# A change to a kernel

A Trainium2 kernel in raw Bass. Each change is traced through the code before it is run; then its result is given, and at the end why.

## The inputs

From the reference program:

~~~python
D_MODEL = 1024
BATCH = 1
SEQ = 256
DEPTH = 1
DEC_BATCH = 8
DEC_SEQ = 1
PAST_LEN = 2048
PAGE_SIZE = 128
MIX_W = D_MODEL
CONV_W = MIX_W // 2
CONV_GROUPS = 4
CONV_K = 3
RET_W = MIX_W // 2
RET_HEADS = 4
RET_HD = RET_W // RET_HEADS
RET_CHUNK = 128
ROPE_BASE = 10000.0
PROJ_W = 3 * CONV_W + 4 * RET_W
N_EXPERTS = 32
TOP_K = 4
D_FF = D_MODEL
SWIGLU_LIMIT = 7.0
SWIGLU_ALPHA = 1.702
EXPERT_BLOCK = 128
RMS_EPS = 1e-6
GN_EPS = 1e-5
kernel_name = "hymba_conv_retention_moe_step"
_drawn_inputs = setup_inputs
def setup_inputs(seed: int = 0) -> dict:
    key = jax.random.key(seed)
    ks = jax.random.split(key, 20)
    f32 = jnp.float32
    nrm = lambda k, s, sc: jax.random.normal(k, s, f32) * sc
    return {
        "x_prompt": nrm(ks[0], (BATCH, SEQ, D_MODEL), 1.0),
        "x_sample": nrm(ks[1], (DEC_BATCH, DEC_SEQ, D_MODEL), 1.0),
        "state_conv": nrm(ks[2], (DEPTH, DEC_BATCH, CONV_K - 1, CONV_W), 1.0),
        "state_ret": nrm(ks[3], (DEPTH, DEC_BATCH, RET_HEADS, RET_HD, RET_HD), 0.5),
        "norm_mix": 1.0 + nrm(ks[4], (DEPTH, D_MODEL), 0.02),
        "w_in": nrm(ks[5], (DEPTH, D_MODEL, PROJ_W), D_MODEL ** -0.5),
        "conv_w": nrm(ks[6], (DEPTH, CONV_K, CONV_W), CONV_K ** -0.5),
        "ret_norm": 1.0 + nrm(ks[7], (DEPTH, RET_W), 0.02),
        "w_out": nrm(ks[8], (DEPTH, MIX_W, D_MODEL), MIX_W ** -0.5),
        "norm_ffn": 1.0 + nrm(ks[9], (DEPTH, D_MODEL), 0.02),
        "w_router": nrm(ks[10], (DEPTH, D_MODEL, N_EXPERTS), D_MODEL ** -0.5),
        "b_router": nrm(ks[11], (DEPTH, N_EXPERTS), 0.01),
        "w_up": nrm(ks[12], (DEPTH, N_EXPERTS, D_MODEL, 2 * D_FF), D_MODEL ** -0.5),
        "b_up": nrm(ks[13], (DEPTH, N_EXPERTS, 2 * D_FF), 0.01),
        "w_down": nrm(ks[14], (DEPTH, N_EXPERTS, D_FF, D_MODEL), D_FF ** -0.5),
        "b_down": nrm(ks[15], (DEPTH, N_EXPERTS, D_MODEL), 0.01),
        "norm_final": 1.0 + nrm(ks[16], (D_MODEL,), 0.02),
    }
def setup_inputs(seed=0):
    import zlib
    import numpy as np
    out = dict(_drawn_inputs(seed))
    spreads = {}
    factors = {'ret_norm': 4.154, 'b_router': 2.799, 'b_up': 8.0, 'b_down': 22.117, 'norm_final': 8.176}
    for name, (base, spread) in spreads.items():
        noise = np.random.default_rng([zlib.crc32(name.encode()), seed]).standard_normal(out[name].shape)
        drawn = base * np.exp(spread * noise) if base else spread * noise
        out[name] = __import__('jax').numpy.asarray(drawn.astype(out[name].dtype))
    for name, factor in factors.items():
        out[name] = (out[name] * factor).astype(out[name].dtype)
    return out
~~~

## The kernel

This version passes the check below. Parts that the changes do not touch are left out, as marked.

~~~python
from contextlib import ExitStack
import concourse.bass as bass
from concourse import mybir
F32 = mybir.dt.float32
F32R = mybir.dt.float32r
I32 = mybir.dt.int32
U32 = mybir.dt.uint32
ALU = mybir.AluOpType
ACT = mybir.ActivationFunctionType
AX = mybir.AxisListType
P = 128
D = 1024
SEQ = 256
NS = 8
T = SEQ + NS
CT = 3
CONV_W = 512
HEADS = 4
HD = 128
CHUNK = 128
PROJ = 7 * 512
E = 32
TOP = 4
FF = 1024
KT = D // P
CAP = 64
OVER = -(-T // CAP)
LIMIT = 7.0
ALPHA = 1.702
RMS_EPS = 1e-6
GN_EPS = 1e-5
W = 256
UC = 4
DC = 2
CPR = UC + DC
FIRST = CPR
RING = 9
TOK = [(0, 128), (128, 128), (256, NS)]
XC, GB, GC, Q, K, V, G = range(7)
ORDER = [K, Q, V, GC, XC, G, GB]
def hybrid_layer(nc, x_prompt, x_sample, state_conv, state_ret, norm_mix, w_in, conv_w, ret_norm, w_out,
                 norm_ffn, w_router, b_router, w_up, b_up, w_down, b_down, norm_final,
                 c_square, c_rope, c_xi, c_route, c_slots, gammas,
                 y_prompt, y_sample, conv_prompt, ret_prompt, conv_sample, ret_sample):
    w_up_v = w_up[0].rearrange("e (c p k) n -> e c p (k n)", p=P, k=2)
    w_down_v = w_down[0].rearrange("e (c p k) n -> e c p (k n)", p=P, k=4)
    with ExitStack() as top:
        def make(ctx):
            def sb(name, shape, dt=F32):
                return ctx.enter_context(nc.sbuf_tensor(name, shape, dt))
            return sb
        def sem(name):
            return top.enter_context(nc.semaphore(name))
        sb = make(top)
        ring_a = sb("ring_a", [P, FIRST, 4 * FF])
        ident = sb("ident", [P, P])
        slots = sb("slots", [P, P])
        minus_half = sb("minus_half", [P, 1])
        x_tok = sb("x_tok", [P, CT, D])
        h_tok = sb("h_tok", [P, CT, D])
        vec = sb("vec", [P, 104])
        pick = sb("pick", [P, CT, CAP])
        rankm = sb("rankm", [P, CT, E])
        gates = sb("gates", [P, CT, E])
        bias_up = sb("bias_up", [P, E, 2, KT])
        counts = sb("counts", [P, E], I32)
        most = sb("most", [P, 1], I32)
        bank = top.enter_context(nc.psum_tensor("bank", [P, 8, 512], F32))
        landed = [sem(f"landed{s}") for s in range(RING)]
        slots_in = sem("slots_in")
        pick_ready = sem("pick_ready")
        out_done = sem("out_done")
        stream = [("u", 0, j) for j in range(UC)]
        for n in range(1, E):
            stream += [("u", n, j) for j in range(UC)] + [("d", n - 1, i) for i in range(DC)]
        stream += [("d", E - 1, i) for i in range(DC)]
        place = {chunk: s for s, chunk in enumerate(stream)}
        def chunk_src(chunk):
            kind, e, j = chunk
            return w_up_v[e, j] if kind == "u" else w_down_v[e, j]
        def last_src(p, c):
            return w_down[0, E - 1, c * 4 * P:(c + 1) * 4 * P, p * 512:(p + 1) * 512].rearrange("(p k) n -> p k n", k=4)
        with ExitStack() as ph:
            sb = make(ph)
            w_ring = sb("w_ring", [P, 2, KT, W])
            xnt = sb("xnt", [P, KT, T])
            mix_in = sb("mix_in", [P, KT, T])
            kr = sb("kr", [P, HEADS, T])
            qr = sb("qr", [P, HEADS, T])
            vt = sb("vt", [P, HEADS, T])
            sg = sb("sg", [P, HEADS, T])
            tmp = sb("tmp", [P, HEADS, T])
            square = sb("square", [P, 7, P])
            rope = sb("rope", [P, 2, T])
            xi = sb("xi", [P, HEADS, CHUNK])
            zeta = sb("zeta", [P, HEADS])
            route = sb("route", [P, E + CT + 33])
            rows = sb("rows", [P, P])
            u_pad = sb("u_pad", [P, HEADS, SEQ + 2])
            packed = sb("packed", [P, 3, NS * HEADS])
            u_s = sb("u_s", [P, HEADS, NS])
            k_tok = sb("k_tok", [P, 2, HEADS, HD])
            v_tok = sb("v_tok", [P, 2, HEADS, HD])
            small = sb("small", [P, 16])
            state = ring_a[:, 5, :].rearrange("p (d e) -> p d e", e=HD)
            outer = ring_a[:, 4, :].rearrange("p (d e) -> p d e", e=HD)
            sample32 = h_tok[0:HEADS * NS, 0, 0:3 * HD].rearrange("p (a d) -> p a d", a=3)
            k_part = h_tok[:, 1, 0:32]
            q_part = h_tok[:, 1, 32:64]
            v_part = h_tok[:, 1, 64:64 + HD]
            o_part = h_tok[:, 1, 192:192 + HD]
            scores = h_tok[:, 2, :].rearrange("p (c h n) -> p c h n", c=2, h=HEADS)
            q_xi = h_tok[:, 0, 512:1024].rearrange("p (h n) -> p h n", h=HEADS)
            state1 = h_tok[:, 1, 512:1024].rearrange("p (h n) -> p h n", h=HEADS)
            g_pairs = k_tok[0:4, 0, 0:2, :].rearrange("p h e -> p (h e)")
            nc_t = sb("nc_t", [P, HEADS, 2 + NS])
            nc_rows = v_tok[0:2 + NS, 0, :, :].rearrange("p h e -> p (h e)")
            w_rt = sb("w_rt", [P, KT, E])
            b_rt = sb("b_rt", [P, E])
            UPPER, MEAN, ONES, DECAY = 0, 1, 2, 3
            TOKEN_BANK = ((2, 3, 4), (5, 6, 4))
            decay = square[:, DECAY:DECAY + HEADS, :]
            x_in = [sem(f"x_in{c}") for c in range(CT)]
            const_in = sem("const_in")
# ... lines 125 to 129 left out
            v_chain = sem("v_chain")
# ... lines 131 to 166 left out
            wo_psum = sem("wo_psum")
# ... lines 168 to 174 left out
            mask_ready = sem("mask_ready")
            rank_psum = sem("rank_psum")
            bu_in = sem("bu_in")
            bu_psum = sem("bu_psum")
            bu_ready = sem("bu_ready")
            x_zero = sem("x_zero")
            xc_used = sem("xc_used")
            gated = sem("gated")
            w_rt_ready = sem("w_rt_ready")
            small_zero = sem("small_zero")
            logits_read = sem("logits_read")
            lg_copied = sem("lg_copied")
            scale_ready = sem("scale_ready")
# ... lines 188 to 197 left out
            ONEH = CT * TOP * E
# ... lines 199 to 207 left out
            def mix_src(j):
                if j < 2 * len(ORDER):
                    at = ORDER[j // 2] * 512 + j % 2 * W
                    return w_in_v[:, :, at:at + W]
                j -= 2 * len(ORDER)
                return w_out_v[:, :, j * W:(j + 1) * W]
            def store_states(sp):
                sp.wait_ge(s2_ready, 1)
                sp.dma_start(ret_prompt[0, 0].rearrange("h d e -> d h e"), state1).then_inc(state1_out, 16)
                sp.wait_ge(snew, 1)
                sp.dma_start(ret_sample[0].rearrange("b h (x d) e -> (b h x) d e", x=4), state).then_inc(state_out, 16)
                sp.wait_ge(ncv_rows, 1)
                sp.dma_start(conv_prompt[0, 0], nc_rows[0:2, :]).then_inc(out_done, 16)
                sp.dma_start(conv_sample[0, :, 1, :], nc_rows[2:2 + NS, :]).then_inc(out_done, 16)
            @block.sync
            def _(sp):
                sp.dma_start(x_tok[:, 0, :], x_prompt[0, 0:P]).then_inc(x_in[0], 16)
                sp.dma_start(ident[:], c_square[:, 0, :]).then_inc(ident_in, 16)
                sp.dma_start(x_tok[:, 1, :], x_prompt[0, P:SEQ]).then_inc(x_in[1], 16)
                sp.wait_ge(x_zero, 1)
                sp.dma_start(x_tok[0:NS, 2, :], x_sample.rearrange("b s d -> (b s) d")).then_inc(x_in[2], 16)
                sp.dma_start(rows[0:8, :], norm_mix.rearrange("a (k p) -> (a k) p", p=P)).then_inc(rows_in, 16)
                sp.dma_start(rows[8:12, :], ret_norm.rearrange("a (k p) -> (a k) p", p=P)).then_inc(rows_in, 16)
                sp.dma_start(rows[12:24, :], conv_w[0].rearrange("j (m p) -> (j m) p", p=P)).then_inc(rows_in, 16)
                sp.dma_start(rows[24:88, :], state_conv[0].rearrange("b j (m p) -> (b j m) p", p=P)).then_inc(rows_in, 16)
                sp.dma_start(rows[88:96, :], norm_ffn.rearrange("a (k p) -> (a k) p", p=P)).then_inc(rows_in, 16)
                sp.dma_start(g_pairs, norm_ffn[0].rearrange("(c n) -> c n", c=4)).then_inc(rows_in, 16)
                sp.dma_start(square[:], c_square[:, 1:8, :]).then_inc(const_in, 16)
                sp.dma_start(rope[:], c_rope).then_inc(const_in, 16)
                sp.dma_start(xi[:], c_xi[:, 0:HEADS, :]).then_inc(const_in, 16)
                sp.dma_start(zeta[:], c_xi[:, HEADS, 0:HEADS]).then_inc(const_in, 16)
                sp.dma_start(route[:], c_route).then_inc(const_in, 16)
                for j in range(2):
                    sp.dma_start(w_ring[:, j], mix_src(j)).then_inc(win[j], 16)
                sp.dma_start(slots[:], c_slots).then_inc(slots_in, 16)
                sp.dma_start(state, state_ret[0].rearrange("b h (x d) e -> (b h x) d e", x=4)).then_inc(state_in, 16)
                sp.dma_start(w_rt[:], w_router[0].rearrange("(k p) e -> p k e", p=P)).then_inc(misc_in, 16)
                sp.dma_start(b_rt[:], b_router.partition_broadcast(P)[:, 0, :]).then_inc(misc_in, 16)
                sp.dma_start(b_up_sb, b_up[0]).then_inc(bu_in, 16)
                sp.dma_start(conv_sample[0, :, 0, :], state_conv[0, :, 1, :]).then_inc(out_done, 16)
                for j in range(2, 2 * len(ORDER) + 4):
                    if j < 2 * len(ORDER) + 2:
                        sp.wait_ge(proj_psum, 2 * (j - 1))
                    else:
                        sp.wait_ge(wo_psum, 2 * (j - 2 * len(ORDER) - 1))
                    sp.dma_start(w_ring[:, j % 2], mix_src(j)).then_inc(win[j % 2], 16)
                    if j >= 5:
                        k = (j - 5) // 2
                        if j == 11:
                            sp.wait_ge(bu_psum, 1)
                        elif j == 13:
                            sp.wait_ge(summed, 5)
                        elif j == 15:
                            store_states(sp)
                        if j % 2 and k < 5:
                            sp.dma_start(ring_a[:, k, :], chunk_src(stream[k])).then_inc(landed[k], 16)
                        elif j == 16:
                            sp.wait_ge(state_out, 16)
                            sp.dma_start(ring_a[:, 5, :], chunk_src(stream[5])).then_inc(landed[5], 16)
                sp.wait_ge(state1_out, 16)
            @block.gpsimd
            def _(pool):
                pool.memset(x_tok[:, 2, :], 0.0).then_inc(x_zero, 1)
                pool.memset(minus_half[:], -0.5).then_inc(g_chain, 1)
                chain = [1]
                def root(out, in_, eps, n):
                    chain[0] += 1
                    pool.tensor_scalar(out, in_, eps, None, ALU.add).then_inc(g_chain, 1)
                    pool.wait_ge(g_chain, chain[0])
                    return pool.tensor_tensor(out, out, minus_half[0:n].broadcast_to(list(out.shape)), ALU.pow)
                def scale(summed, at):
                    for c, (t0, n) in enumerate(TOK):
                        pool.wait_ge(summed, c + 1)
                        root(small[0:n, at + 3 + c:at + 4 + c], small[0:n, at + c:at + c + 1], RMS_EPS, n).then_inc(scale_ready, 1)
                scale(ssq_done, 0)
                pool.wait_ge(ssq2, 2 * CT)
                chain[0] += 1
                pool.tensor_tensor(small[:, 9:12], small[:, 6:9], small[:, 9:12], ALU.add).then_inc(g_chain, 1)
                pool.wait_ge(g_chain, chain[0])
                root(small[:, 9:12], small[:, 9:12], RMS_EPS, P).then_inc(scale_ready, 1)
            @block.tensor
            def _(pe):
                def turn(out, in_, n):
                    return pe.transpose(out, in_, ident[0:n, 0:n])
# ... lines 292 to 323 left out
                def run(j):
                    for _ in project(j):
                        pass
# ... lines 327 to 453 left out
            def _(act):
                chain = [0]
                def link(ins):
                    chain[0] += 1
                    ins.then_inc(a_chain, 1)
                    act.wait_ge(a_chain, chain[0])
# ... lines 460 to 474 left out
                def out(j, dst, fn=ACT.Copy):
                    for m in range(4):
                        act.wait_ge(proj_psum, 4 * j + m + 1)
                        nc.scalar.activation(dst[:, m, :], bank[:, m, 0:T], fn).then_inc(proj_out, 1)
# ... lines 479 to 514 left out
                def squares(half):
                    for c, (t0, n) in enumerate(TOK):
                        act.wait_ge(ht_psum1, 3 * (4 * half + 3) + c + 1)
                        i = CT * half + c
                        if i:
                            act.wait_ge(ssq2, i)
                        at = (6, 9)[half] + c
                        nc.scalar.activation(junk[0:n, 0:2, :], bank[0:n, TOKEN_BANK[half][c], :]
                                             .rearrange("p (a b) -> p a b", a=2), ACT.Square, scale=D ** -0.5,
                                             accum_out=small[0:n, at:at + 1]).then_inc(ssq2, 1)
                for m in range(KT):
                    act.wait_ge(wo_psum, m + 1)
                    nc.scalar.activation(xnt[:, m, :], bank[:, m % 2, 0:T], ACT.Copy).then_inc(wo_out, 1)
                    if m == 0:
                        act.wait_ge(small_zero, 1)
                    if m == 4:
                        squares(0)
                act.wait_ge(lg_psum, KT)
                nc.scalar.activation(lg_rows, bank[0:E, 7, 0:T], ACT.Copy).then_inc(lg_copied, 1)
                squares(1)
                act.wait_ge(top_ready, 1)
                nc.scalar.activation(gate, gate, ACT.Exp).then_inc(exp_ready, 1)
                act.wait_ge(scale_ready, CT + 1)
                for c, (t0, n) in enumerate(TOK):
                    act.wait_ge(h_ready, CT + c + 1)
                    nc.scalar.activation(x_tok[0:n, c, :], h_tok[0:n, c, :], ACT.Copy, scale=small[0:n, 9 + c:10 + c])
            @block.vector
            def _(dve):
                chain = [0]
                def link(ins):
                    chain[0] += 1
                    ins.then_inc(v_chain, 1)
                    dve.wait_ge(v_chain, chain[0])
                tt, ts, stt = nc.vector.tensor_tensor, nc.vector.tensor_scalar, nc.vector.scalar_tensor_tensor
                nc.vector.memset(small[:, 14:15], GN_EPS).then_inc(eps_ready, 1)
                nc.vector.memset(small[:, 6:12], 0.0).then_inc(small_zero, 1)
                for c, (t0, n) in enumerate(TOK):
                    dve.wait_ge(scale_ready, c + 1)
                    ts(h_tok[0:n, c, :], x_tok[0:n, c, :], small[0:n, 3 + c:4 + c], None, ALU.mult).then_inc(x_scaled, 1)
                dve.wait_ge(const_in, 16 * 5)
                dve.wait_ge(vec_ready, 1)
# ... lines 556 to 645 left out
                def gate_conv(m):
                    dve.wait_ge(proj_psum, 24 + m + 1)
                    tt(mix_in[:, m, :], mix_in[:, m, :], bank[:, m, 0:T], ALU.mult).then_inc(gated, 1)
# ... lines 649 to 682 left out
                top = top8[:, :, 0:TOP]
                tt(gate, top, top8[:, :, 0:1].broadcast_to([P, CT, TOP]), ALU.subtract).then_inc(top_ready, 1)
                dve.wait_ge(v_chain, chain[0])
                link(nc.vector.tensor_copy(idxf, idx8[:, :, 0:TOP]))
                iota = route[:, 0:E]
# ... lines 688 to 695 left out
                link(nc.vector.reciprocal(gsum, gsum))
                link(tt(gate, gate, gsum.rearrange("p (c a) -> p c a", a=1).broadcast_to([P, CT, TOP]), ALU.mult))
                dve.wait_ge(rank_psum, 1)
                link(stt(out=rankm[:], in0=bank[:, 3, 0:CT * E].rearrange("p (c e) -> p c e", c=CT), scalar=1.0,
                         in1=mask, op0=ALU.add, op1=ALU.mult))
                link(ts(rankm[:], rankm[:], -1.0, None, ALU.add))
                dve.wait_ge(slots_in, 16)
                tt(pick[:], slots[:, 0:CAP].rearrange("p (a s) -> p a s", a=1).broadcast_to([P, CT, CAP]),
                   rankm[:, :, 0:1].broadcast_to([P, CT, CAP]), ALU.is_equal).then_inc(pick_ready, 1)
                dve.wait_ge(rank_psum, 2)
                link(nc.vector.tensor_copy(counts[:], bank[:, 4, 0:E]))
                link(nc.vector.tensor_reduce(most[:], counts[:], AX.X, ALU.max))
                link(tt(prod.rearrange("p c k e -> p (c k) e"), onehot.rearrange("p c k e -> p (c k) e"),
                        gate.rearrange("p c (k a) -> p (c k) a", a=1).broadcast_to(each), ALU.mult))
                link(nc.vector.tensor_reduce(gates[:], prod.rearrange("p c k e -> p c e k"), AX.X, ALU.add))
        with ExitStack() as ph:
            sb = make(ph)
            ring_b = sb("ring_b", [P, RING - FIRST, 4 * FF])
            xg = sb("xg", [P, 512])
            xs = sb("xs", [P, 2, KT, CAP])
            h_rows = sb("h_rows", [P, FF])
            hb = sb("hb", [P, 2, KT, CAP])
            sig = sb("sig", [P, KT, CAP])
            av = sb("av", [P, KT, CAP])
            y_rows = sb("y_rows", [P, 512])
            gated_pick = sb("gated_pick", [P, CT, P])
            spread = sb("spread", [P, 2, T])
            gt = sb("gt", [E, T])
            b_down_sb = sb("b_down_sb", [E, D])
            g_fin = sb("g_fin", [P, D])
            st = sb("st", [P, 16])
            weighted = [h_rows[:, 0:512], h_rows[:, 512:1024], xg[0:NS, :]]
            mm_done = sem("mm_done")
            xg_psum = sem("xg_psum")
            xg_copied = sem("xg_copied")
            xt_psum = sem("xt_psum")
            xs_ready = sem("xs_ready")
            marked = sem("marked")
            marks_gated = sem("marks_gated")
# ... lines 735 to 752 left out
            bd_in = sem("bd_in")
# ... lines 754 to 766 left out
            H, Y, X, HT, C = 0, 2, 3, 4, 6
            YL, CL = (Y, H), (C, HT)
            SUMS = CT * (E + 2)
            LAST = E * CPR
            def ring(s):
                r = s % RING
                return ring_a[:, r, :] if r < FIRST else ring_b[:, r - FIRST, :]
            def ups_done(n):
                return place["u", n, UC - 1] + 1 if isinstance(n, int) else LAST + UC + (n - E) * CPR
            def downs_done(n):
                return place["d", n, DC - 1] + 1 if isinstance(n, int) else LAST + CPR + (n - E) * CPR
            def landings(r):
                return 16 * len(range(r, LAST, RING)) + 16 * (r in (place["d", E - 1, p] % RING for p in range(2)))
            def greatest_load(eng):
                return eng.value_load(most[0:1, 0:1], min_val=0, max_val=T)
# ... lines 782 to 797 left out
            def _(sp):
                for s in range(FIRST, LAST):
                    if s >= RING:
                        sp.wait_ge(mm_done, s - RING + 1)
                    if s >= LAST - 2:
                        for c in range(2):
                            sp.dma_start(ring(s)[:, c * 2 * FF:(c + 1) * 2 * FF].rearrange("p (k n) -> p k n", k=4),
                                         last_src(s - LAST + 2, c)).then_inc(landed[s % RING], 16)
                        continue
                    sp.dma_start(ring(s), chunk_src(stream[s])).then_inc(landed[s % RING], 16)
                    if s == FIRST:
                        sp.dma_start(b_down_sb[:], b_down[0]).then_inc(bd_in, 16)
                    if s == 2 * RING:
                        sp.dma_start(g_fin[:], norm_final.rearrange("(a d) -> a d", a=1)
                                     .partition_broadcast(P)[:, 0, :]).then_inc(gf_in, 16)
                def overflow(e, k):
                    sp.wait_ge(mm_done, k * CPR + LAST)
                    for j in range(CPR):
                        sp.dma_start(ring(j), w_up_v[e, j] if j < UC else w_down_v[e, j - UC]).then_inc(landed[j], 16)
                each_overflow(sp, greatest_load(sp), overflow)
                for c in range(2):
                    sp.wait_ge(fin_ready, c + 1)
                    sp.wait_ge(fin_rows, c + 1)
                    sp.dma_start(y_prompt[0, c * P:(c + 1) * P, :], h_tok[:, c, :]).then_inc(stored, 16)
                sp.wait_ge(fin_ready, 3)
                sp.wait_ge(fin_rows, 3)
                sp.dma_start(y_sample.rearrange("b s d -> (b s) d"), h_tok[0:NS, 2, :]).then_inc(stored, 16)
                sp.wait_ge(stored, 48)
                sp.wait_ge(out_done, 16 * 3)
            @block.gpsimd
            def _(pool):
                for c, (t0, n) in enumerate(TOK):
                    if c == 0:
                        pool.wait_ge(fin_eps, 1)
                    pool.wait_ge(fin_ssq, c + 1)
                    pool.tensor_tensor(st[0:n, 6 + c:7 + c], st[0:n, c:c + 1], st[0:n, 3 + c:4 + c], ALU.add).then_inc(fin_chain, 1)
                    pool.wait_ge(fin_chain, c + 1)
                    pool.tensor_tensor(st[0:n, 6 + c:7 + c], st[0:n, 6 + c:7 + c], minus_half[0:n], ALU.pow).then_inc(fin_scale, 1)
            @block.tensor
            def _(pe):
                def gather(n):
                    pe.wait_ge(pick_ready, n + 1)
                    if not isinstance(n, int):
                        pe.wait_ge(spread_copied, n)
                    elif n >= 3:
                        pe.wait_ge(spread_copied, n - 2)
                    elif n:
                        pe.wait_ge(xs_ready, n)
                    for c in range(CT):
                        for half in range(2):
                            mm = pe.matmul(bank[half * CAP:(half + 1) * CAP, X, :].rearrange("q (c k p) -> q c p k", c=2, k=2),
                                           pick[:, c, :],
                                           x_tok[:, c, half * 512:(half + 1) * 512], start=(c == 0), stop=(c == CT - 1))
                    mm.then_inc(xg_psum, 1)
                def turn_x(n):
                    pe.wait_ge(xg_copied, n + 1)
                    for j in range(4):
                        mm = pe.transpose(bank[:, X, j * P:(j + 1) * P], xg[:, j * P:(j + 1) * P], ident[:])
                    mm.then_inc(xt_psum, 1)
                def turn_marks(n, gathered):
                    pe.wait_ge(marks_gated, n + 1)
                    pe.wait_ge(xs_ready, gathered)
                    if not (isinstance(n, int) and n == 0):
                        pe.wait_ge(spread_copied, n)
                    for c, (t0, m) in enumerate(TOK):
                        mm = pe.transpose(bank[:, X, t0:t0 + m], gated_pick[0:m, c, :], ident[0:m, 0:m])
                    mm.then_inc(spread_psum, 1)
                def up(n, j, src):
                    x = xs[:, n % 2 if isinstance(n, int) else 0, j, :]
                    for b in range(2):
                        for half in range(2):
                            mm = pe.matmul(bank[half * CAP:(half + 1) * CAP, H + b, :].rearrange("q (k p) -> q p k", k=4), x,
                                           src[:, half * FF + b * 512:half * FF + (b + 1) * 512],
                                           start=(j == 0), stop=(j == KT - 1))
                    return mm
                def turn_h(n):
                    pe.wait_ge(h_copied, 2 * n + 2)
                    if not (isinstance(n, int) and n == 0):
                        pe.wait_ge(biased, n)
                    for j in range(KT):
                        mm = pe.transpose(bank[:, HT + j // 4, j % 4 * P:(j % 4 + 1) * P], h_rows[:, j * P:(j + 1) * P],
                                          ident[:])
                    mm.then_inc(ht_psum, 1)
                def down(i, src):
                    for k in range(2):
                        for half in range(2):
                            mm = pe.matmul(bank[half * CAP:(half + 1) * CAP, Y, :], av[:, 2 * i + k, :],
                                           src[:, k * D + half * 512:k * D + (half + 1) * 512],
                                           start=(i == 0 and k == 0), stop=(i == KT // 2 - 1 and k == 1))
                    return mm
                def part(s, j):
                    return ring(s)[:, j % 2 * 2 * FF:(j % 2 + 1) * 2 * FF]
# ... lines 890 to 907 left out
                def down_last(p, j, src):
                    for half in range(2):
                        mm = pe.matmul(bank[half * CAP:(half + 1) * CAP, YL[p], 0:256], av[:, j, :],
                                       src[:, j * 512 + half * 256:j * 512 + (half + 1) * 256],
                                       start=(j == 0), stop=(j == KT - 1))
                    return mm
# ... lines 914 to 926 left out
                def bias(c):
                    t0, m = TOK[c]
                    if c == 0:
                        pe.wait_ge(gt_ready, 1)
                        pe.wait_ge(bd_in, 16)
                    else:
                        pe.wait_ge(comb_added, c)
                    for half in range(2):
                        mm = pe.matmul(bank[0:m, C + half, :], gt[:, t0:t0 + m], b_down_sb[:, half * 512:(half + 1) * 512],
                                       start=True, stop=True)
                    mm.then_inc(comb_psum, 1)
# ... lines 938 to 1025 left out
            def _(act):
                def gather_out(n):
                    act.wait_ge(xg_psum, n + 1)
                    if not (isinstance(n, int) and n == 0):
                        act.wait_ge(xt_psum, n)
                    nc.scalar.activation(xg[:], bank[:, X, :], ACT.Copy).then_inc(xg_copied, 1)
                def spread_out(n):
                    act.wait_ge(spread_psum, n + 1)
                    if not (isinstance(n, int) and n < 2):
                        act.wait_ge(comb_psum, CT * n if isinstance(n, int) else 2 * CT + CT * n)
                    nc.scalar.activation(spread[:, n % 2 if isinstance(n, int) else 0, :], bank[:, X, 0:T],
                                         ACT.Copy).then_inc(spread_copied, 1)
                def h_out(n):
                    act.wait_ge(mm_done, ups_done(n))
                    if not (isinstance(n, int) and n == 0):
                        act.wait_ge(ht_psum, n)
                    for b in range(2):
                        nc.scalar.activation(h_rows[:, b * 512:(b + 1) * 512], bank[:, H + b, :],
                                             ACT.Copy).then_inc(h_copied, 1)
                def sigmoid(n):
                    act.wait_ge(clamped, n + 1)
                    if not (isinstance(n, int) and n == 0):
                        act.wait_ge(act_ready, n)
                    nc.scalar.activation(sig[:], hb[:, 0], ACT.Sigmoid, scale=ALPHA).then_inc(sig_ready, 1)
                def y_out(n):
                    act.wait_ge(mm_done, downs_done(n))
                    act.wait_ge(comb_psum, CT + CT * n if isinstance(n, int) else 2 * CT + CT * n)
                    nc.scalar.activation(y_rows[:], bank[:, Y, :], ACT.Copy).then_inc(y_copied, 1)
                def y_out_last(p):
                    act.wait_ge(mm_done, place["d", E - 1, p] + 1)
                    if p == 0:
                        act.wait_ge(comb_psum, CT * E)
                    nc.scalar.activation(y_rows[:, p * 256:(p + 1) * 256], bank[:, YL[p], 0:256],
                                         ACT.Copy).then_inc(y_copied, 1)
                def square_part(p, c, done):
                    n = TOK[c][1]
                    nc.scalar.activation(sig[0:n].rearrange("p j s -> p (j s)"), h_tok[0:n, c, p * 512:(p + 1) * 512],
                                         ACT.Square, scale=D ** -0.5,
                                         accum_out=st[0:n, 3 * p + c:3 * p + c + 1]).then_inc(done, 1)
                gather_out(0)
                for n in range(E):
                    if n >= 2:
                        y_out(n - 2)
                    if n >= 1:
                        sigmoid(n - 1)
                    if n < E - 1:
                        gather_out(n + 1)
                    if n == 0:
                        act.wait_ge(gt_psum, 1)
                        nc.scalar.activation(gt[:], bank[0:E, C, 0:T], ACT.Copy).then_inc(gt_ready, 1)
                    else:
                        spread_out(n - 1)
# ... lines 1078 to 1090 left out
                def overflow(e, k):
                    n = k + E
                    gather_out(n)
                    spread_out(n)
                    h_out(n)
                    sigmoid(n)
                    y_out(n)
                def part_again(k):
                    for c in range(CT):
                        act.wait_ge(comb_added, k * CT + SUMS - CT + c + 1)
                        act.wait_ge(fin_part, CT)
                        if c:
                            act.wait_ge(fin_redone, c)
                        square_part(0, c, fin_redone)
                    act.wait_ge(fin_redone, CT)
                    act.wait_ge(weighed_again, 1)
# ... lines 1107 to 1113 left out
                for c in range(CT):
# ... lines 1115 to 1117 left out
                    nc.scalar.activation(h_tok[0:n, c, 0:512], weighted[c], ACT.Copy,
                                         scale=st[0:n, 6 + c:7 + c]).then_inc(fin_rows, 1)
            @block.vector
            def _(dve):
                tt, ts, stt = nc.vector.tensor_tensor, nc.vector.tensor_scalar, nc.vector.scalar_tensor_tensor
                def at(e):
                    return slice(e, e + 1) if isinstance(e, int) else bass.ds(e, 1)
                def mark(n, e):
                    dve.wait_ge(xg_psum, n)
                    tt(pick[:], slots[:, 0:CAP].rearrange("p (a s) -> p a s", a=1).broadcast_to([P, CT, CAP]),
                       rankm[:, :, e].broadcast_to([P, CT, CAP]), ALU.is_equal).then_inc(pick_ready, 1)
                def mark_gates(n, e):
                    if not (isinstance(n, int) and n == 0):
                        dve.wait_ge(spread_psum, n)
                    tt(gated_pick[:], slots[:].rearrange("p (a s) -> p a s", a=1).broadcast_to([P, CT, P]),
                       rankm[:, :, e].broadcast_to([P, CT, P]), ALU.is_equal).then_inc(marked, 1)
                    dve.wait_ge(marked, n + 1)
                    tt(gated_pick[:], gated_pick[:], gates[:, :, e].broadcast_to([P, CT, P]),
                       ALU.mult).then_inc(marks_gated, 1)
                def x_out(n):
                    dve.wait_ge(xt_psum, n + 1)
                    if not (isinstance(n, int) and n < 2):
                        dve.wait_ge(mm_done, ups_done(n - 2) if isinstance(n, int) else LAST)
                    tt(xs[:, n % 2 if isinstance(n, int) else 0].rearrange("p (h j) s -> p j h s", h=2),
                       bank[:, X, :].rearrange("p (j h s) -> p j h s", j=4, h=2),
                       vec[:, 96:104].rearrange("p (h j a) -> p j h a", h=2, a=1).broadcast_to([P, 4, 2, CAP]),
                       ALU.mult).then_inc(xs_ready, 1)
                def bias_clamp(n, e):
                    dve.wait_ge(ht_psum, n + 1)
                    if not (isinstance(n, int) and n == 0):
                        dve.wait_ge(act_ready, n)
                    tt(hb[:].rearrange("p h j s -> p j h s"),
                       bank[:, HT:HT + 2, :].rearrange("p a (j h s) -> p (a j) h s", h=2, s=CAP),
                       bias_up[:, e, :, :].rearrange("p a h j -> p j h a").broadcast_to([P, KT, 2, CAP]),
                       ALU.add).then_inc(biased, 1)
                    dve.wait_ge(biased, n + 1)
                    ts(hb[:, 0], hb[:, 0], LIMIT, None, ALU.min).then_inc(clamped, 1)
                    ts(hb[:, 1], hb[:, 1], LIMIT, -LIMIT, ALU.min, ALU.max).then_inc(lin_ready, 1)
                def activate(n, used):
                    dve.wait_ge(clamped, n + 1)
                    dve.wait_ge(lin_ready, n + 1)
                    stt(out=hb[:, 1], in0=hb[:, 1], scalar=1.0, in1=hb[:, 0],
                        op0=ALU.add, op1=ALU.mult).then_inc(lin_used, 1)
                    dve.wait_ge(lin_used, n + 1)
                    dve.wait_ge(sig_ready, n + 1)
                    if used is not None:
                        dve.wait_ge(mm_done, used)
                    tt(av[:], sig[:], hb[:, 1], ALU.mult).then_inc(act_ready, 1)
                def add(q, c):
                    t0, m = TOK[c]
                    dve.wait_ge(comb_psum, q + 1)
                    if not (isinstance(q, int) and q < CT):
                        dve.wait_ge(comb_added, q - CT + 1)
                    rows = h_tok[0:m, c, :].rearrange("p (a b) -> p a b", a=2)
                    tt(rows, rows, bank[0:m, C:C + 2, :], ALU.add).then_inc(comb_added, 1)
                nc.vector.memset(st[:], 0.0)
                x_out(0)
                for n in range(E):
                    if n >= 1:
                        bias_clamp(n - 1, at(n - 1))
                    if n < E - 1:
                        mark(n + 1, at(n + 1))
                    if n >= 1:
                        activate(n - 1, None if n < 2 else downs_done(n - 2))
                        mark_gates(n - 1, at(n - 1))
                        add(CT * (n - 1), 0)
                    if n < E - 1:
                        x_out(n + 1)
                    if n >= 1:
# ... lines 1187 to 1194 left out
                def add_last(p, c):
                    m = TOK[c][1]
                    i = CT * p + c
                    dve.wait_ge(comb_psum, CT * E + i + 1)
                    dve.wait_ge(comb_added, CT * (E - 1) + c + 1)
                    rows = h_tok[0:m, c, p * 512:(p + 1) * 512].rearrange("p (a b) -> p a b", a=2)
                    tt(rows, rows, bank[0:m, CL[i % 2]:CL[i % 2] + 2, 0:256], ALU.add).then_inc(comb_added, 1)
                def weigh(c):
                    m = TOK[c][1]
                    return tt(weighted[c], h_tok[0:m, c, 0:512], g_fin[0:m, 0:512], ALU.mult)
# ... lines 1205 to 1212 left out
                def next_ranks(r):
                    ts(rankm[:], rankm[:], -float(CAP), None, ALU.add).then_inc(ranks_moved, 1)
                    dve.wait_ge(ranks_moved, r)
                    dve.sem_inc(dve_passed, 1)
                def overflow(e, k):
                    n = k + E
                    mark(n, at(e))
                    mark_gates(n, at(e))
                    x_out(n)
                    bias_clamp(n, at(e))
                    activate(n, None)
                    for c in range(CT):
                        add(2 * CT + CT * n + c, c)
                def weigh_again(k):
                    dve.wait_ge(comb_added, k * CT + SUMS)
                    for c in range(CT):
                        ins = weigh(c)
                    ins.then_inc(weighed_again, 1)
                    dve.wait_ge(weighed_again, 1)
                    dve.wait_ge(fin_redone, CT)
# ... lines 1233 to 1239 left out
def shape_constants():
# ... lines 1241 to 1255 left out
    half = HD // 2
# ... lines 1257 to 1259 left out
    rope = np.zeros((P, 2, T), f)
# ... lines 1261 to 1269 left out
    slots = np.tile(np.arange(P, dtype=f) % CAP, (P, 1))
    gammas = [(float(np.exp(lg[h])), float(np.exp(lg[h] * f(CHUNK)))) for h in range(HEADS)]
    return {"c_square": sq, "c_rope": rope, "c_xi": xi, "c_route": route, "c_slots": slots}, gammas
_INS = ["x_prompt", "x_sample", "state_conv", "state_ret", "norm_mix", "w_in", "conv_w", "ret_norm", "w_out",
        "norm_ffn", "w_router", "b_router", "w_up", "b_up", "w_down", "b_down", "norm_final"]
_OUTS = [(1, SEQ, D), (NS, 1, D), (1, 1, 2, CONV_W), (1, 1, HEADS, HD, HD), (1, NS, 2, CONV_W),
         (1, NS, HEADS, HD, HD)]
def build(nc, inputs):
    import numpy as np
    consts, gammas = shape_constants()
    arrays, args = {}, []
    for name, a in [(n, inputs[n]) for n in _INS] + list(consts.items()):
        a = np.ascontiguousarray(a)
        arrays[f"in_{name}"] = a
        args.append(nc.dram_tensor(f"in_{name}", a.shape, mybir.dt.from_np(a.dtype), kind="ExternalInput").ap())
    outs = [nc.dram_tensor(f"out_{i}", shape, F32, kind="ExternalOutput").ap() for i, shape in enumerate(_OUTS)]
    hybrid_layer(nc, *args, gammas, *outs)
    return arrays
def kernel(**inputs):
    import concourse.bacc as _bacc
    from concourse.bass_utils import run_bass_kernel_spmd as _run
    nc = _bacc.Bacc("TRN2", target_bir_lowering=False, num_devices=1)
    arrays = build(nc, inputs)
    r = _run(nc, [arrays], core_ids=[0])
    return tuple(r.results[0][f"out_{i}"] for i in range(len(_OUTS)))
~~~

## The check

Each version is built for the chip and then run in the instruction-level simulator with its race detector on. The run must end, and the outputs must be finite and agree with the reference within bounds. A version can fail by a data race, a semaphore race, a deadlock, NaN or inf, wrong values, a read of memory that it has not written, or a refusal by the build. The simulator fills memory that was never written with NaN and refuses most reads of bytes that still belong to an earlier tile.

## Change 1, to the kernel above

~~~diff
--- before.py
+++ after.py
@@ -2,7 +2,7 @@
 import concourse.bass as bass
 from concourse import mybir
 F32 = mybir.dt.float32
-F32R = mybir.dt.float32r
+BF16 = mybir.dt.bfloat16
 I32 = mybir.dt.int32
 U32 = mybir.dt.uint32
 ALU = mybir.AluOpType
@@ -42,6 +42,7 @@
                  norm_ffn, w_router, b_router, w_up, b_up, w_down, b_down, norm_final,
                  c_square, c_rope, c_xi, c_route, c_slots, gammas,
                  y_prompt, y_sample, conv_prompt, ret_prompt, conv_sample, ret_sample):
+    import numpy as np
     w_up_v = w_up[0].rearrange("e (c p k) n -> e c p (k n)", p=P, k=2)
     w_down_v = w_down[0].rearrange("e (c p k) n -> e c p (k n)", p=P, k=4)
     with ExitStack() as top:
@@ -53,6 +54,7 @@
             return top.enter_context(nc.semaphore(name))
         sb = make(top)
         ring_a = sb("ring_a", [P, FIRST, 4 * FF])
+        ring_b = sb("ring_b", [P, RING - FIRST, 4 * FF])
         ident = sb("ident", [P, P])
         slots = sb("slots", [P, P])
         minus_half = sb("minus_half", [P, 1])
@@ -60,12 +62,18 @@
         h_tok = sb("h_tok", [P, CT, D])
         vec = sb("vec", [P, 104])
         pick = sb("pick", [P, CT, CAP])
+        pick_b = sb("pick_b", [P, CT, CAP], BF16)
+        xn_s = sb("xn_s", [P, D], BF16)
         rankm = sb("rankm", [P, CT, E])
         gates = sb("gates", [P, CT, E])
         bias_up = sb("bias_up", [P, E, 2, KT])
         counts = sb("counts", [P, E], I32)
         most = sb("most", [P, 1], I32)
         bank = top.enter_context(nc.psum_tensor("bank", [P, 8, 512], F32))
+        xn = ring_b[:, 2, 0:CT * D].rearrange("p (c d) -> p c d", c=CT)
+        xn_p = x_tok[:].rearrange("p c d -> p (c d)").bitcast(BF16).rearrange("p (c a d) -> p c a d", c=2, a=3)
+        def piece(c, a):
+            return xn_p[:, c, a, :] if c < 2 else xn_s[32 * a:32 * a + NS, :]
         landed = [sem(f"landed{s}") for s in range(RING)]
         slots_in = sem("slots_in")
         pick_ready = sem("pick_ready")
@@ -82,16 +90,26 @@
             return w_down[0, E - 1, c * 4 * P:(c + 1) * 4 * P, p * 512:(p + 1) * 512].rearrange("(p k) n -> p k n", k=4)
         with ExitStack() as ph:
             sb = make(ph)
-            w_ring = sb("w_ring", [P, 2, KT, W])
-            xnt = sb("xnt", [P, KT, T])
-            mix_in = sb("mix_in", [P, KT, T])
-            kr = sb("kr", [P, HEADS, T])
+            carved = [0, 0]
+            def carve(pair, *shape):
+                size = int(np.prod(shape))
+                view = ring_b[:, pair, carved[pair]:carved[pair] + size]
+                carved[pair] += size
+                if len(shape) == 2:
+                    return view.rearrange("p (a b) -> p a b", a=shape[0])
+                return view.rearrange("p (a b c) -> p a b c", a=shape[0], b=shape[1])
+            w_ring = ring_b[:, 2, :].rearrange("p (s k w) -> p s k w", s=2, k=KT)
+            xnt = carve(0, KT, T)
+            kr = carve(0, HEADS, T)
+            rope = carve(0, 2, T)
+            w_rt = carve(0, KT, E)
+            mix_in = carve(1, KT, T)
+            v_tok = carve(1, 2, HEADS, HD)
+            square = carve(1, 7, P)
             qr = sb("qr", [P, HEADS, T])
             vt = sb("vt", [P, HEADS, T])
             sg = sb("sg", [P, HEADS, T])
             tmp = sb("tmp", [P, HEADS, T])
-            square = sb("square", [P, 7, P])
-            rope = sb("rope", [P, 2, T])
             xi = sb("xi", [P, HEADS, CHUNK])
             zeta = sb("zeta", [P, HEADS])
             route = sb("route", [P, E + CT + 33])
@@ -100,7 +118,6 @@
             packed = sb("packed", [P, 3, NS * HEADS])
             u_s = sb("u_s", [P, HEADS, NS])
             k_tok = sb("k_tok", [P, 2, HEADS, HD])
-            v_tok = sb("v_tok", [P, 2, HEADS, HD])
             small = sb("small", [P, 16])
             state = ring_a[:, 5, :].rearrange("p (d e) -> p d e", e=HD)
             outer = ring_a[:, 4, :].rearrange("p (d e) -> p d e", e=HD)
@@ -115,7 +132,6 @@
             g_pairs = k_tok[0:4, 0, 0:2, :].rearrange("p h e -> p (h e)")
             nc_t = sb("nc_t", [P, HEADS, 2 + NS])
             nc_rows = v_tok[0:2 + NS, 0, :, :].rearrange("p h e -> p (h e)")
-            w_rt = sb("w_rt", [P, KT, E])
             b_rt = sb("b_rt", [P, E])
             UPPER, MEAN, ONES, DECAY = 0, 1, 2, 3
             TOKEN_BANK = ((2, 3, 4), (5, 6, 4))
@@ -178,6 +194,8 @@
             bu_psum = sem("bu_psum")
             bu_ready = sem("bu_ready")
             x_zero = sem("x_zero")
+            xn_zero = sem("xn_zero")
+            xn_ready = sem("xn_ready")
             xc_used = sem("xc_used")
             gated = sem("gated")
             w_rt_ready = sem("w_rt_ready")
@@ -269,6 +287,7 @@
             def _(pool):
                 pool.memset(x_tok[:, 2, :], 0.0).then_inc(x_zero, 1)
                 pool.memset(minus_half[:], -0.5).then_inc(g_chain, 1)
+                pool.memset(xn_s[:], 0.0).then_inc(xn_zero, 1)
                 chain = [1]
                 def root(out, in_, eps, n):
                     chain[0] += 1
@@ -537,7 +556,14 @@
                 act.wait_ge(scale_ready, CT + 1)
                 for c, (t0, n) in enumerate(TOK):
                     act.wait_ge(h_ready, CT + c + 1)
-                    nc.scalar.activation(x_tok[0:n, c, :], h_tok[0:n, c, :], ACT.Copy, scale=small[0:n, 9 + c:10 + c])
+                    if c == 0:
+                        act.wait_ge(wo_psum, KT)
+                    nc.scalar.activation(xn[0:n, c, :], h_tok[0:n, c, :], ACT.Copy,
+                                         scale=small[0:n, 9 + c:10 + c]).then_inc(xn_ready, 1)
+                act.wait_ge(xn_zero, 1)
+                for c, (t0, n) in enumerate(TOK):
+                    act.wait_ge(xn_ready, c + 1)
+                    nc.scalar.activation(piece(c, 0)[0:n], xn[0:n, c, :], ACT.Copy)
             @block.vector
             def _(dve):
                 chain = [0]
@@ -702,6 +728,9 @@
                 dve.wait_ge(slots_in, 16)
                 tt(pick[:], slots[:, 0:CAP].rearrange("p (a s) -> p a s", a=1).broadcast_to([P, CT, CAP]),
                    rankm[:, :, 0:1].broadcast_to([P, CT, CAP]), ALU.is_equal).then_inc(pick_ready, 1)
+                dve.wait_ge(pick_ready, 1)
+                for a in (32, 64):
+                    nc.vector.tensor_copy(rankm[a:a + NS, 2, :], rankm[0:NS, 2, :])
                 dve.wait_ge(rank_psum, 2)
                 link(nc.vector.tensor_copy(counts[:], bank[:, 4, 0:E]))
                 link(nc.vector.tensor_reduce(most[:], counts[:], AX.X, ALU.max))
@@ -710,7 +739,6 @@
                 link(nc.vector.tensor_reduce(gates[:], prod.rearrange("p c k e -> p c e k"), AX.X, ALU.add))
         with ExitStack() as ph:
             sb = make(ph)
-            ring_b = sb("ring_b", [P, RING - FIRST, 4 * FF])
             xg = sb("xg", [P, 512])
             xs = sb("xs", [P, 2, KT, CAP])
             h_rows = sb("h_rows", [P, FF])
@@ -721,10 +749,14 @@
             gated_pick = sb("gated_pick", [P, CT, P])
             spread = sb("spread", [P, 2, T])
             gt = sb("gt", [E, T])
-            b_down_sb = sb("b_down_sb", [E, D])
             g_fin = sb("g_fin", [P, D])
+            b_down_sb = g_fin[0:E, :]
+            rest = [ring_b[:, 2, CT * D:4 * FF], h_rows[:], ring_b[:, 2, CT * D:4 * FF]]
             st = sb("st", [P, 16])
             weighted = [h_rows[:, 0:512], h_rows[:, 512:1024], xg[0:NS, :]]
+            rest_ready = [sem(f"rest_ready{c}") for c in range(CT)]
+            second = [sem(f"second{c}") for c in range(CT)]
+            split_done = sem("split_done")
             mm_done = sem("mm_done")
             xg_psum = sem("xg_psum")
             xg_copied = sem("xg_copied")
@@ -804,9 +836,12 @@
                             sp.dma_start(ring(s)[:, c * 2 * FF:(c + 1) * 2 * FF].rearrange("p (k n) -> p k n", k=4),
                                          last_src(s - LAST + 2, c)).then_inc(landed[s % RING], 16)
                         continue
+                    if s == RING - 1:
+                        sp.wait_ge(xg_psum, 2)
+                        sp.wait_ge(split_done, CT)
                     sp.dma_start(ring(s), chunk_src(stream[s])).then_inc(landed[s % RING], 16)
                     if s == FIRST:
-                        sp.dma_start(b_down_sb[:], b_down[0]).then_inc(bd_in, 16)
+                        sp.dma_start(b_down_sb, b_down[0]).then_inc(bd_in, 16)
                     if s == 2 * RING:
                         sp.dma_start(g_fin[:], norm_final.rearrange("(a d) -> a d", a=1)
                                      .partition_broadcast(P)[:, 0, :]).then_inc(gf_in, 16)
@@ -843,11 +878,18 @@
                         pe.wait_ge(spread_copied, n - 2)
                     elif n:
                         pe.wait_ge(xs_ready, n)
-                    for c in range(CT):
+                    if isinstance(n, int) and n < 2:
+                        parts = [(pick[0:m, c, :], xn[0:m, c, :]) for c, (t0, m) in enumerate(TOK)]
+                    else:
+                        if isinstance(n, int) and n == 2:
+                            pe.wait_ge(split_done, CT)
+                        parts = [(pick_b[:, c, :], xn_p[:, c, a, :]) for c in range(2) for a in range(3)]
+                        parts.append((pick_b[0:64 + NS, 2, :], xn_s[0:64 + NS, :]))
+                    for i, (marks, rows) in enumerate(parts):
                         for half in range(2):
                             mm = pe.matmul(bank[half * CAP:(half + 1) * CAP, X, :].rearrange("q (c k p) -> q c p k", c=2, k=2),
-                                           pick[:, c, :],
-                                           x_tok[:, c, half * 512:(half + 1) * 512], start=(c == 0), stop=(c == CT - 1))
+                                           marks, rows[:, half * 512:(half + 1) * 512], start=(i == 0),
+                                           stop=(i == len(parts) - 1))
                     mm.then_inc(xg_psum, 1)
                 def turn_x(n):
                     pe.wait_ge(xg_copied, n + 1)
@@ -1062,7 +1104,14 @@
                     nc.scalar.activation(sig[0:n].rearrange("p j s -> p (j s)"), h_tok[0:n, c, p * 512:(p + 1) * 512],
                                          ACT.Square, scale=D ** -0.5,
                                          accum_out=st[0:n, 3 * p + c:3 * p + c + 1]).then_inc(done, 1)
+                def second_piece(c):
+                    n = TOK[c][1]
+                    act.wait_ge(rest_ready[c], 1)
+                    nc.scalar.activation(piece(c, 1)[0:n], rest[c][0:n], ACT.Copy).then_inc(second[c], 1)
+                second_piece(0)
+                second_piece(1)
                 gather_out(0)
+                second_piece(2)
                 for n in range(E):
                     if n >= 2:
                         y_out(n - 2)
@@ -1124,7 +1173,8 @@
                     return slice(e, e + 1) if isinstance(e, int) else bass.ds(e, 1)
                 def mark(n, e):
                     dve.wait_ge(xg_psum, n)
-                    tt(pick[:], slots[:, 0:CAP].rearrange("p (a s) -> p a s", a=1).broadcast_to([P, CT, CAP]),
+                    marks = pick if isinstance(n, int) and n < 2 else pick_b
+                    tt(marks[:], slots[:, 0:CAP].rearrange("p (a s) -> p a s", a=1).broadcast_to([P, CT, CAP]),
                        rankm[:, :, e].broadcast_to([P, CT, CAP]), ALU.is_equal).then_inc(pick_ready, 1)
                 def mark_gates(n, e):
                     if not (isinstance(n, int) and n == 0):
@@ -1171,12 +1221,29 @@
                     rows = h_tok[0:m, c, :].rearrange("p (a b) -> p a b", a=2)
                     tt(rows, rows, bank[0:m, C:C + 2, :], ALU.add).then_inc(comb_added, 1)
                 nc.vector.memset(st[:], 0.0)
+                def remainder(c):
+                    n = TOK[c][1]
+                    if c == 2:
+                        dve.wait_ge(split_done, 1)
+                    tt(rest[c][0:n], xn[0:n, c, :], piece(c, 0)[0:n], ALU.subtract).then_inc(rest_ready[c], 1)
+                def third_piece(c):
+                    n = TOK[c][1]
+                    dve.wait_ge(rest_ready[c], 1)
+                    dve.wait_ge(second[c], 1)
+                    tt(piece(c, 2)[0:n], rest[c][0:n], piece(c, 1)[0:n], ALU.subtract).then_inc(split_done, 1)
+                remainder(0)
+                remainder(1)
+                third_piece(0)
+                third_piece(1)
                 x_out(0)
+                remainder(2)
                 for n in range(E):
                     if n >= 1:
                         bias_clamp(n - 1, at(n - 1))
                     if n < E - 1:
                         mark(n + 1, at(n + 1))
+                    if n == 0:
+                        third_piece(2)
                     if n >= 1:
                         activate(n - 1, None if n < 2 else downs_done(n - 2))
                         mark_gates(n - 1, at(n - 1))
~~~

### Trace

1. The hunks, in order.
- `F32R` becomes `BF16`; `import numpy as np` is added inside the function.
- `ring_b` [P,3,4096] moves to the outer stack. New: `pick_b`, `xn_s`, the views `xn` (`ring_b[:, 2, 0:3072]`) and `xn_p` (`x_tok` as bf16), and `piece(c, a)`.
- `w_ring, xnt, kr, rope, w_rt, mix_in, v_tok, square` become carvings of `ring_b`.
- Semaphores `xn_zero` and `xn_ready`; Pool clears `xn_s`.
- ACT writes `xn`, then the first bf16 pieces.
- DVE copies `rankm[0:8, 2]` to partitions 32 and 64.
- `b_down_sb` becomes `g_fin[0:E, :]`; `rest`, `rest_ready`, `second` and `split_done` are new.
- The SP load of slot 8 gets two waits.
- `gather` uses fp32 `xn` for n<2, then seven bf16 products.
- ACT gets `second_piece`; `mark` picks `pick` or `pick_b`; DVE gets `remainder` and `third_piece`.

2. Do the carvings fit 4096 words? Pair 0: 2112+1056+528+256 = 3952. Pair 1: 2112+1024+896 = 4032. `w_ring` is exactly 4096. `xn_p` holds 2·3·1024 = 6144 bf16, equal to 3072 words. All fit.

3. Space. The outer stack in bytes: 98304+49152+512+512+4+12288+12288+416+768+384+2048+384+384+2048+128+4 = 179624. Phase two adds 2048+4096+4096+4096+2048+2048+2048+1536+2112+1056+4096+64 = 29344, so 208968. The old phase two had the same without `pick_b` and `xn_s` (2432 less) but with a separate `b_down_sb` (4096 more): 210632, and that build fitted. Phase one's printed tensors come to 179624+28832 = 208456, also below 210632; any tensor in the omitted lines is unknown.

4. Does writing `xn` overrun `w_ring`? ACT has `act.wait_ge(wo_psum, KT)` before the first write. `wo_psum` at 8 means all w_out products, the last readers of `w_ring`, are done. Whether some scratch view in the omitted lines aliases `w_ring` cannot be seen.

5. Does a piece overwrite live `x_tok`? `piece(0, 0)` covers bytes 0..2047. It follows the loop that waited `h_ready` up to 6, so the residual sums have read every chunk. The fp32 read of each `xn[c]` waits `xn_ready` c+1. The clear of `xn_s` is awaited through `xn_zero`. These closings hold.

6. The rank copies: `nc.vector.tensor_copy(rankm[a:a + NS, 2, :], rankm[0:NS, 2, :])` has one input, at partition 0, and an output at 32 or 64. `rankm` was finished by a linked `ts`. Its `pick` reader is awaited by `pick_ready` 1. Later, `gated_pick` is transposed only over `0:m`, 8 rows for c=2, so the copies do not leak into the spread. `xn_s` is zero outside its three groups of eight, so the 72-row product adds only three pieces.

7. Startup order in phase two. ACT: second 0, second 1, `gather_out(0)`, second 2. DVE: remainder 0, remainder 1, third 0, third 1, `x_out(0)`, remainder 2, `mark(1)`, third 2.
Third 0 waits `second[0]`, which needs only remainder 0. `x_out(0)` needs `xt_psum` 1, hence `gather_out(0)`, which follows second 1 on ACT. Second 2 needs remainder 2, after `x_out(0)`. No cycle appears.

8. Is slot 8's load safe and live? It waits `xg_psum` 2 (both fp32 gathers done) and `split_done` 3 (all remainder readers done). Slot 8 is ("d",0,0), while expert 0's up chunks are slots 0..3 and expert 1's 4..7. `gather(1)` needs `pick_ready` 2 and `xs_ready` 1, neither of which needs slot 8.

9. Shared `rest`. `rest[0]` and `rest[2]` are the same words. `remainder(2)` waits `split_done` 1, raised by third 0, which had waited ACT's `second[0]`. `rest[1]` is `h_rows`; ACT's `h_out(0)` waits `mm_done` 4, which follows `xs_ready` 1, from `x_out(0)`, later than third 1 on DVE's FIFO queue. Ordered.

10. `g_fin` over `b_down_sb`. The overwrite at s=18 has waited `mm_done` 10, chunks 0..9, so expert 0's downs are done. `bias(0..2)` read `b_down_sb`; they come before combine 0. Whether PE issues `bias(2)` before the second down chunk of expert 0 lies in omitted lines, with the order of the `comb_added` waits. This stays open, a possible race only.

11. `gather` for n≥2: `pick_b` and `xn_p` are both bf16, with fp32 sums in PSUM. `pick_b` is first written by `mark(2)`, awaited by `pick_ready` 3; the pieces by `split_done` 3. `mark(3)` and the last, `mark(31)`, rewrite `pick_b` after `xg_psum` n. The overflow `mark` also chooses `pick_b`. Three 8-bit significands carry an fp32 value, so values are not in doubt.

12. Operand legality of the new Vector instructions, with partitions.
- `remainder(c)`: in0 `xn[0:n]` at 0, in1 `piece(c, 0)` at 0, for c=2 `xn_s[0:8]`. Equal.
- `third_piece(0)` and `(1)`: `rest` at 0, `xn_p[:, c, 1]` at 0. Equal.
- `third_piece(2)`: `tt(piece(c, 2)[0:n], rest[c][0:n], piece(c, 1)[0:n], ALU.subtract)`. Here in0 is `ring_b[0:8, 2, 3072:4096]`, starting at partition 0. in1 is `xn_s[32:40]`, starting at partition 32. Output starts at 64. Both inputs are in SBUF and neither is a scalar.
The Trainium skill, on the Vector engine, says that the compiler back end compares the start partitions of a `tensor_tensor`'s SBUF inputs and refuses the instruction with NCC_IBIR297 when they differ. It also describes a hang on the chip with such a pair. Nothing in the code moves either operand: `piece` fixes `32 * a`, and `rest[2]` has no partition offset. The instruction is emitted unconditionally at trip n=0.

13. Weighing. The ordering of the split, the slot 8 load and the aliases that can be seen hold. The `g_fin` alias is only possible as a fault, and would be met in simulation. The mismatched inputs of `third_piece(2)` are certain on every schedule and are met at the build, before any run. The forecast is a refusal by the build; the remaining doubt is whether the build used here applies that back-end rule.

Verdict before the run: the build refuses it (chance of passing: 15 in 100).

### Result

The version passed the check. It also gave the right result on a Trainium2 chip.

## Why change 1 passed

A near version failed with a data race:

~~~text
RaceCondition: Single-core race (core 0)
READ(rankm) without proper synchronization with prior op WRITE(rankm) which is DVE instruction #129, but this READ is only synchronized with DVE instructions through #128.
Prior Instruction I-1105 : DVE TensorCopy wait:S[v_chain]>=66 out=[dt.float32@rankm_set+3136:[[96, 8], [1, 32]]] in=[dt.float32@rankm_set+64:[[96, 8], [1, 32]]]  update:S[v_chain]++1
Current Instruction I-1108 : DVE TensorTensor wait:S[slots_in]>=16 out=[dt.float32@pick_set:[[192, 128], [1, 192]]] in=[dt.float32@slots_set:[[128, 128], [0, 3], [1, 64]], dt.float32@rankm_set:[[96, 128], [32, 3], [0, 64]]] op=AluOpType.is_equal  update:S[pick_ready]++1
~~~

From that version to this one:

~~~diff
--- before.py
+++ after.py
@@ -726,12 +726,11 @@
                          in1=mask, op0=ALU.add, op1=ALU.mult))
                 link(ts(rankm[:], rankm[:], -1.0, None, ALU.add))
-                for a in (32, 64):
-                    nc.vector.tensor_copy(rankm[a:a + NS, 2, :], rankm[0:NS, 2, :]).then_inc(v_chain, 1)
-                chain[0] += 2
                 dve.wait_ge(slots_in, 16)
                 tt(pick[:], slots[:, 0:CAP].rearrange("p (a s) -> p a s", a=1).broadcast_to([P, CT, CAP]),
                    rankm[:, :, 0:1].broadcast_to([P, CT, CAP]), ALU.is_equal).then_inc(pick_ready, 1)
+                dve.wait_ge(pick_ready, 1)
+                for a in (32, 64):
+                    nc.vector.tensor_copy(rankm[a:a + NS, 2, :], rankm[0:NS, 2, :])
                 dve.wait_ge(rank_psum, 2)
-                dve.wait_ge(v_chain, chain[0])
                 link(nc.vector.tensor_copy(counts[:], bank[:, 4, 0:E]))
                 link(nc.vector.tensor_reduce(most[:], counts[:], AX.X, ALU.max))
~~~

The likeliest place to break is the pair of unsynchronised copies into `rankm`. The near version put them before the `pick` comparison, which reads all 128 partitions of `rankm`. The only wait between them and that read was `slots_in`; the `v_chain` wait came later. The message names exactly this: the write at `rankm_set+3136` (row length 96, so partition 32, chunk 2), DVE instruction #129, while the reader I-1108 was synchronised only through #128. The second copy likely had the same fault.

Here the comparison comes first, behind the linked `ts`, and `dve.wait_ge(pick_ready, 1)` holds the copies until that read has ended. The copies increment nothing, but four `link(...)` calls printed after them wait for later DVE instructions. The message's wording, "synchronized with DVE instructions through #128", counts a wait on a later DVE instruction as covering earlier ones, so `mark(1)` and `mark_gates` read ordered bytes.

The rule comes from the message, and the Trainium skill agrees: program order on the Vector engine does not make a same-engine read-after-write safe. The chip run was correct; the near version on a chip is not run.

The trace in hindsight. Steps 12 and 13 went wrong. They took `tt(piece(c, 2)[0:n], rest[c][0:n], piece(c, 1)[0:n], ALU.subtract)` at c=2, with inputs in quadrants 0 and 1, as a certain refusal. Its quadrants are right, and the Trainium skill does state NCC_IBIR297 for it, but this build accepted the instruction, so that check did not stop it here. The forecast rested on this build applying the back end's check, which step 13 named only as the remaining doubt.

Step 12 mentioned the hang without applying its condition. The output starts at partition 64. The next DVE instruction is `x_out(1)`, whose output `xs` starts at partition 0, so by the skill's model it is held, and no later instruction is exposed. No hang follows from the printed code.

Step 6 saw the `pick_ready` wait but not who orders the copies before the reads in `mark` and `mark_gates`; the later `link` calls do. Step 10's possible race on `g_fin` was not reported by the run. The byte totals of step 3 recount correctly.

To carry over. When an in-place patch of a buffer is added beside a reader on the Vector engine, check both sides: a wait between that reader and the patch, and a wait on the patch or a later instruction before the next reader. For two SBUF inputs in different quadrants, work through the skill's hang condition, held instructions included, before forecasting a failure.
